# A change to a kernel

A Trainium2 kernel in raw Bass. Each change is traced through the code before it is run; then its result is given, and at the end why.

## The inputs

From the reference program:

~~~python
D_MODEL = 1024
BATCH = 1
SEQ = 256
DEPTH = 2
MLA_HEADS = 4
MLA_NOPE = 128
MLA_ROPE = 64
MLA_V = 128
MLA_Q_RANK = 384
MLA_KV_RANK = 256
ROPE_THETA = 10000.0
DIFF_HEADS = 4
DIFF_QK = 64
DIFF_V = 2 * DIFF_QK
MIX_WIDTH = MLA_HEADS * MLA_V + DIFF_HEADS * DIFF_V
IN_SIZES = (MLA_Q_RANK, MLA_KV_RANK, MLA_ROPE,
            DIFF_HEADS * 2 * DIFF_QK, DIFF_HEADS * 2 * DIFF_QK, DIFF_HEADS * DIFF_V)
IN_COLS = MLA_Q_RANK + MLA_KV_RANK + MLA_ROPE + 3 * DIFF_HEADS * 2 * DIFF_QK
NUM_BUCKETS = 32
MAX_DISTANCE = 128
D_FF_DENSE = 2816
N_EXPERTS = 8
TOP_K = 2
D_FF_EXPERT = 3584
N_DENSE = (DEPTH + 1) // 2
N_MOE = DEPTH // 2
DN_ALPHA = (2 * DEPTH) ** 0.25
DN_BETA = (8 * DEPTH) ** -0.25
BLOCK_Q = 128
PLE_DIM = 256
N_EVEN = (DEPTH + 1) // 2
N_ODD = DEPTH // 2
RG_WIDTH = 512
RG_BLOCKS = 8
RG_BLOCK = RG_WIDTH // RG_BLOCKS
RG_CONV = 4
RG_C = 8.0
ML_HEADS = 4
ML_HEAD_DIM = 128
ML_WIDTH = ML_HEADS * ML_HEAD_DIM
ML_CONV = 4
ML_CHUNK = 64
AT_HEADS = 16
def setup_inputs(seed=0):
    out = dict(first_inputs(seed))
    for name, value in second_inputs(seed + 1).items():
        if name != "x":
            out[name + "_2"] = value
    return out
def setup_inputs(seed=0):
    import zlib
    import numpy as np
    out = dict(_drawn_inputs(seed))
    spreads = {}
    factors = {'mla_q_norm': 8.0,
     'mla_kv_norm': 8.0,
     'diff_lambda': 2.745,
     'diff_norm': 6.262,
     'norm_ple_2': 5.795,
     'rg_b_a_2': 8.0,
     'rg_b_x_2': 8.0,
     'ml_conv_b_2': 7.6,
     'at_q_norm_2': 8.0,
     'at_k_norm_2': 8.0,
     'at_sinks_2': 52.279,
     'ff_conv_b_2': 4.494}
    for name, (base, spread) in spreads.items():
        noise = np.random.default_rng([zlib.crc32(name.encode()), seed]).standard_normal(out[name].shape)
        drawn = base * np.exp(spread * noise) if base else spread * noise
        out[name] = __import__('jax').numpy.asarray(drawn.astype(out[name].dtype))
    for name, factor in factors.items():
        out[name] = (out[name] * factor).astype(out[name].dtype)
    return out
~~~

## The kernel

This version passes the check below. Parts that the changes do not touch are left out, as marked.

~~~python
import math
from contextlib import ExitStack
import numpy as np
import concourse.bass as bass
from concourse import mybir
ALU = mybir.AluOpType
ACT = mybir.ActivationFunctionType
F = mybir.dt.float32
I32 = mybir.dt.int32
FR = mybir.dt.float32r
AX = mybir.AxisListType.X
MUL, ADD, SUB, MAX, MIN = ALU.mult, ALU.add, ALU.subtract, ALU.max, ALU.min
P = 128
CAP = 128
NP = 256 // CAP
NS = 3
NX = 4
# ... lines 18 to 88 left out
    def tick(self, *names):
        self.n += self.step
        self.name(*names)
        return self.sem, self.step
# ... lines 93 to 95 left out
    def of(self, name):
        return self.sem, (self.known.get(name, self.step) if self.draft else self.known[name])
# ... lines 98 to 103 left out
    def add(self, name, src, shape, by="cols", ring=NS):
# ... lines 105 to 197 left out
def program(nc, ctx, d, out, known, draft):
    T, V, A, G, Y = nc.tensor, nc.vector, nc.scalar, nc.gpsimd, nc.sync
# ... lines 200 to 219 left out
    SC = sb("SC", [P, 1024])
    AR = sb("arena", [P, AREA])
# ... lines 222 to 233 left out
    more = Side(sig, "_again", again_loads(d), NS + NX)
# ... lines 235 to 264 left out
    def claim_bank(b, but=()):
# ... lines 266 to 314 left out
    def hi_to(s, n, end=None):
        while s.hi_at < min(n, len(s.w.units) if end is None else end):
# ... lines 317 to 324 left out
    def lo_to(s, n, end=None):
        while s.lo_at < min(n, len(s.w.units) if end is None else end):
# ... lines 327 to 405 left out
    def rsqrt(y, val, x1, hv):
# ... lines 407 to 409 left out
        V.tensor_scalar(y.bitcast(I32), x1.bitcast(I32), -1.0, float(0x5F3759DF), MUL, ADD).then_inc(*dve.tick())
# ... lines 411 to 431 left out
    def dve_scales(name, i, w, inv_n, eps, at=256):
# ... lines 433 to 435 left out
        if not isinstance(eps, (list, float)):
# ... lines 437 to 465 left out
        V.tensor_reduce(nm, L, AX, MAX, negate=True).then_inc(*dve.tick(f"{st}.m{u}"))
# ... lines 467 to 524 left out
        l, which = n // 2, n % 2 + 1
# ... lines 526 to 1396 left out
    SE, GC8 = ar(4096, 2, CAP), ar(4352, 8)
    XE = [x.rearrange("p a b -> p (a b)")[:, 0:8 * CAP].rearrange("p (k c) -> p k c", k=8) for x in XX]
    YE = [x.rearrange("p a b -> p (a b)")[:, 1024:2048] for x in XX]
    ST = [x[:, 4, :] for x in YY]
    HH = [[x[:, k * 512:(k + 1) * 512] for x in (YHf, YLf)] for k in range(2)]
    GU = [[PSM[:, 2 * k + m, :] for m in range(2)] for k in range(2)]
    YB, TB, MB = [PSM[:, 4 + h, :] for h in range(2)], PSM[:, 6, :], PSM[:, 7, :]
    RL, RPOS, RMSK, RGATE, RRANK, RS2 = (SC[:, 512 + 16 * n:528 + 16 * n] for n in range(6))
    PIX, GEFF = SC[:, 1016:1017], SC[:, 908:912]
    XS, YS, G0 = flat(XT[:, 0:4, :]), flat(XT[:, 4:8, :]), ar(4608, 1024)
    BACK = [G0, XS, YS, G0]
    T8, GTT, EQ, RSM = SC[:, 608:624], SC[:, 640:768], SC[:, 768:896], SC[:, 896:920]
    def pe_router():
        ps = claim(2)
        for t in range(2):
            T.wait_ge(*act.of(f"m1ln.k{t}"))
            if t:
                T.wait_ge(*dve.of("m1ln.k1"))
            for k in range(8):
                i = T.matmul(ps[:, t * 8:(t + 1) * 8], XT[:, k, t * P:(t + 1) * P], S("router")[:, k * 8:(k + 1) * 8],
                             start=k == 0, stop=k == 7)
        i.then_inc(*pe.tick("mo.lg"))
        drained(2, (dve, "mo.lg"))
        hold_clock(2 + 1, 4)
        ps = claim(2)
        T.wait_ge(*dve.of("mo.msk"))
        T.matmul(ps[:, 0:8], C("tri"), RMSK[:, 0:8], start=True, stop=True)
        T.matmul(ps[:, 8:16], C("tri"), RMSK[:, 8:16], start=True, stop=False)
        T.matmul(ps[:, 8:16], ones, RMSK[:, 0:8], start=False, stop=True).then_inc(*pe.tick("mo.pos"))
        ps = claim(0)
        T.matmul(ps[:, 0:8], ones, RMSK[:, 0:8], start=True, stop=False)
        T.matmul(ps[:, 0:8], ones, RMSK[:, 8:16], start=False, stop=True).then_inc(*pe.tick("mo.sum"))
        drained(0, (dve, "mo.sum"))
        drained(2, (dve, "mo.pos"))
        hold_clock(3, 3)
    def act_router():
        for t in range(2):
            A.wait_ge(*dve.of(f"m1ln.X{t}"))
            A.activation(ACC[:, t, :], X[:, t, :], ACT.Copy, scale=ALPHA).then_inc(*act.tick(f"mo.acc{t}"))
        A.wait_ge(*dve.of("mo.df"))
        A.activation(RSM[:, 2:4], RSM[:, 0:2], ACT.Exp).then_inc(*act.tick("mo.e"))
    def dve_router():
        ps = pair(2)
        V.wait_ge(*pe.of("mo.lg"))
        V.tensor_copy(RL, ps[:, 0:16]).then_inc(*dve.tick("mo.lg"))
        V.wait_ge(*dve.last())
        g4 = GTT.rearrange("p (t e j) -> p t e j", t=2, e=8)
        e4 = EQ.rearrange("p (t e j) -> p t e j", t=2, e=8)
        rl = RL.rearrange("p (t e) -> p t e", t=2)
        lj, le = rl.unsqueeze(2).to_broadcast([P, 2, 8, 8]), rl.unsqueeze(3).to_broadcast([P, 2, 8, 8])
        V.tensor_tensor(e4, lj, le, ALU.is_equal).then_inc(*dve.tick())
        V.tensor_tensor(g4, lj, le, ALU.is_gt).then_inc(*dve.tick())
        V.wait_ge(*dve.last())
        V.tensor_tensor(e4, e4, C("tri8").rearrange("p (e j) -> p e j", e=8).unsqueeze(1).to_broadcast([P, 2, 8, 8]), MUL
                        ).then_inc(*dve.tick())
        V.wait_ge(*dve.last())
        V.tensor_tensor(g4, g4, e4, ADD).then_inc(*dve.tick())
        V.wait_ge(*dve.last())
        V.tensor_reduce(RRANK, GTT.rearrange("p (n j) -> p n j", j=8), AX, ADD).then_inc(*dve.tick("mo.rank"))
        V.wait_ge(*dve.last())
        V.tensor_scalar(RMSK, RRANK, 2.0, None, ALU.is_lt).then_inc(*dve.tick("mo.msk"))
        for t in range(2):
            V.max(T8[:, t * 8:(t + 1) * 8], RL[:, t * 8:(t + 1) * 8]).then_inc(*dve.tick("mo.t8"))
        V.wait_ge(*dve.last())
        tv = T8.rearrange("p (t e) -> p t e", t=2)
        V.tensor_tensor(RSM[:, 0:2], tv[:, :, 1], tv[:, :, 0], SUB).then_inc(*dve.tick("mo.df"))
        V.wait_ge(*pe.of("mo.pos"))
        V.tensor_copy(RPOS, ps[:, 0:16]).then_inc(*dve.tick("mo.pos"))
        V.wait_ge(*dve.last())
    def dve_gates():
        V.wait_ge(*act.of("mo.e"))
        V.tensor_scalar(RSM[:, 4:6], RSM[:, 2:4], 1.0, None, ADD).then_inc(*dve.tick())
        V.wait_ge(*dve.last())
        V.reciprocal(RSM[:, 4:6], RSM[:, 4:6]).then_inc(*dve.tick())
        V.wait_ge(*dve.last())
        V.tensor_tensor(RSM[:, 6:8], RSM[:, 4:6], RSM[:, 2:4], MUL).then_inc(*dve.tick())
        V.tensor_scalar(RGATE, RRANK, 0.0, None, ALU.is_equal).then_inc(*dve.tick())
        V.tensor_scalar(RS2, RRANK, 1.0, None, ALU.is_equal).then_inc(*dve.tick())
        V.wait_ge(*dve.last())
        for t in range(2):
            r = slice(t * 8, (t + 1) * 8)
            V.tensor_scalar(RGATE[:, r], RGATE[:, r], RSM[:, 4 + t:5 + t], None, MUL).then_inc(*dve.tick())
            V.wait_ge(*dve.last())
            V.scalar_tensor_tensor(RGATE[:, r], RS2[:, r], RSM[:, 6 + t:7 + t], RGATE[:, r], MUL, ADD).then_inc(*dve.tick("mo.gate"))
# ... lines 1481 to 1487 stand in the diff
        def each(x):
            return x.rearrange("p (r t e) -> p r t e", r=2, t=2)
        kept, at, both, row = EQ[:, 0:16], EQ[:, 16:32], EQ[:, 32:64], EQ[:, 64:96]
        back, in7, to, in8, spare = (EQ[:, 96 + 4 * n:100 + 4 * n] for n in range(5))
        te = "p (t e) -> p t e"
        V.tensor_scalar(kept, RPOS, float(CAP), None, ALU.is_lt).then_inc(*dve.tick())
        V.scalar_tensor_tensor(at.rearrange(te, t=2), C("iota")[:, 0:8].unsqueeze(1).to_broadcast([P, 2, 8]), 128.0,
                               RPOS.rearrange(te, t=2), MUL, ADD).then_inc(*dve.tick())
        V.tensor_scalar(spare, C("iota")[:, 0:4], 128.0, 1024.0, MUL, ADD).then_inc(*dve.tick())
        V.wait_ge(*dve.last())
        for r in range(2):
            V.scalar_tensor_tensor(both[:, 16 * r:16 * r + 16], RRANK, float(r), kept, ALU.is_equal, MUL).then_inc(*dve.tick())
        V.tensor_scalar(spare, spare, PIX, None, ADD).then_inc(*dve.tick())
        V.wait_ge(*dve.last())
        for r in range(2):
            V.tensor_tensor(row[:, 16 * r:16 * r + 16], both[:, 16 * r:16 * r + 16], at, MUL).then_inc(*dve.tick())
        V.wait_ge(*dve.last())
        yield
        rt = "p (r t) -> p r t"
        for x, y, n in ((back, row, 7), (in7, both, 7), (to, row, 8), (in8, both, 8)):
            V.tensor_reduce(x.rearrange(rt, r=2), each(y)[:, :, :, 0:n], AX, ADD).then_inc(*dve.tick())
        V.wait_ge(*dve.last())
        V.tensor_tensor(in8, in8, spare, MUL).then_inc(*dve.tick())
        V.tensor_tensor(to, to, spare, ADD).then_inc(*dve.tick())
        V.tensor_tensor(GEFF, in7, RSM[:, 4:8], MUL).then_inc(*dve.tick("mo.geff"))
        V.wait_ge(*dve.last())
        V.tensor_tensor(to, to, in8, SUB).then_inc(*dve.tick())
        V.wait_ge(*dve.last())
        V.tensor_copy(IDX[:, 0:4], to).then_inc(*dve.tick())
        V.tensor_copy(IDX[:, 4:8], back).then_inc(*dve.tick("mo.idx"))
    def pool_rows():
        for e in range(1, 8):
            G.wait_ge(*dve.of(f"f0.hl{e}"))
            G.dma_start(XD[128 * e:128 * e + 128, :], d["x"][128 * (e % 2):128 * (e % 2) + 128, :]).then_inc(*filled.tick("all"))
    def pool_experts():
        G.wait_ge(*filled.of("all"))
        G.wait_ge(*dve.of("mo.idx"))
        for n in range(4):
            G.indirect_dma_start(out=XD, out_offset=bass.IndirectOffsetOnAxis(ap=IDX[:, n:n + 1], axis=0),
                                 in_=X[:, n % 2, :], in_offset=None).then_inc(*sent.tick("all"))
        G.wait_ge(*sent.of("all"))
        for e in range(1, 8):
            if e > 1:
                G.wait_ge(*pe.of(f"xe{e - 1}.1"))
            G.dma_start(XS, XD[128 * e:128 * e + 128, :]).then_inc(*rows_in.tick(e))
            G.wait_ge(*act.of(f"y{e - 1}.1"))
            G.dma_start(YD[128 * e - 128:128 * e, :], YS).then_inc(*rows_out.tick(e - 1))
        G.wait_ge(*rows_out.of(6))
        for n in range(4):
            if n == 1:
                G.wait_ge(*pe.of("xe7.1"))
            if n == 3:
                G.wait_ge(*dve.of("back0"))
            G.indirect_dma_start(out=BACK[n], out_offset=None, in_=YD,
                                 in_offset=bass.IndirectOffsetOnAxis(ap=IDX[:, 4 + n:5 + n], axis=0)
                                 ).then_inc(*back_in[n].tick(n))
    def gather_bank(e, b):
        return YB[1] if (e, b) == (0, 1) else MB
    def scatter_bank(e, n):
        return bk(n) if e == 7 else MB
    def by_matrix(s, e):
        return s is more or e == 7
    def pe_experts(s):
        mb = []
        def take_mb():
            for z, name in mb:
                T.wait_ge(*z.of(name))
        def prepare(e):
            T.wait_ge(*dve.of("mo.gate"))
            T.wait_ge(*s.dve.of(f"sel{e}"))
            take_mb()
            for t in range(2):
                T.transpose(MB[:, t * P:(t + 1) * P], SE[:, t, :], ident)
            for t in range(2):
                i = T.matmul(MB[:, 256:257], SE[:, t, :], RGATE[:, t * 8 + e:t * 8 + e + 1], start=t == 0, stop=t == 1)
            i.then_inc(*s.pe.tick(f"st{e}"))
            mb[:] = [(s.act, f"st{e}")]
        def gather(e, b):
            to = gather_bank(e, b)
            if to is MB:
                take_mb()
            if s is main and e:
                T.wait_ge(*rows_in.of(e))
                for k in range(4):
                    i = T.transpose(to[:, k * CAP:(k + 1) * CAP], XS[:, (4 * b + k) * P:(4 * b + k + 1) * P], ident)
            else:
                for k in range(4):
                    for t in range(2):
                        i = T.matmul(to[:, k * CAP:(k + 1) * CAP], X[:, t, (4 * b + k) * P:(4 * b + k + 1) * P], SE[:, t, :],
# ... lines 1577 to 1672 left out
        for i in range(4):
            drained(i, (s.dve, "end"))
    def act_experts(s):
        end = s.w.moe_end[1]
# ... lines 1677 to 1692 left out
        for e in range(8):
            for j in range(7):
                hi_to(s, s.w.un[f"g{e}.{j}.1"][1] + NU, end)
# ... lines 1696 to 1703 left out
                hi_to(s, s.w.un[f"u{e}.{j}.1"][1] + NU, end)
                if j == 4 and e < 7 and by_matrix(s, e + 1):
                    hi_to(s, s.w.un[f"d{e}.{j - 1}.1"][1] + NU, end)
# ... lines 1707 to 1709 left out
            hi_to(s, s.w.un[f"d{e}.5.0"][1] + NU, end)
            turned(e, 6)
            hi_to(s, s.w.un[f"d{e}.5.1"][1] + NU, end)
            if e < 7:
                gathered(e + 1, 1)
            hi_to(s, s.w.un[f"d{e}.6.1"][1] + NU, end)
# ... lines 1716 to 1724 left out
    def dve_experts(s, o):
        end = s.w.moe_end[1]
        def select(e):
# ... lines 1728 to 1732 left out
            for t in range(2):
                n, io = t * 8 + e, C("iota")[:, o:o + CAP]
# ... lines 1735 to 1746 left out
            if not by_matrix(s, e):
                V.tensor_tensor(HT[(e + j) % 2], TH[(e + j) % 2], GU[(e + j) % 2][1], MUL).then_inc(*s.dve.tick(f"h{e}.{j}"))
                return
            if j == 0:
                V.wait_ge(*s.act.of(f"st{e}"))
            V.scalar_tensor_tensor(HT[(e + j) % 2], TH[(e + j) % 2], GC8[:, e:e + 1], GU[(e + j) % 2][1], MUL, MUL
                                   ).then_inc(*s.dve.tick(f"h{e}.{j}"))
        def scattered(e, n):
            t, h = n // 2, n % 2
            a = ACC[:, t, h * 512:(h + 1) * 512]
            V.wait_ge(*s.pe.of(f"sc{e}.{n}"))
            if s is main:
                V.wait_ge(*dve.of(f"back{2 + t}"))
            elif e > 0:
                V.wait_ge(*s.dve.of(f"sc{e - 1}.{n}"))
            V.tensor_tensor(a, a, scatter_bank(e, n), ADD).then_inc(*s.dve.tick(f"sc{e}.{n}"))
        def given(e):
            for h in range(2):
                V.wait_ge(*s.act.of(f"y{e}.{h}"))
                V.tensor_tensor(YE[1][:, h * 512:(h + 1) * 512], YB[h], YE[0][:, h * 512:(h + 1) * 512].bitcast(F), SUB
                                ).then_inc(*s.dve.tick(f"y{e}.{h}"))
        def returned(n):
            t = n % 2
            V.wait_ge(*back_in[n].of(n))
            V.wait_ge(*act.of(f"mo.acc{t}"))
            if n > 1:
                V.wait_ge(*dve.of(f"back{n - 2}"))
            V.scalar_tensor_tensor(ACC[:, t, :], BACK[n], GEFF[:, n:n + 1], ACC[:, t, :], MUL, ADD).then_inc(*dve.tick(f"back{n}"))
        places = dve_places()
        select(0)
        if s is main:
            dve_gates()
        gathered(0, 0)
        gathered(0, 1)
        for e in range(8):
            for j in range(7):
                lo_to(s, s.w.un[f"g{e}.{j}.1"][1] + NU, end)
                if j:
                    turned(e, j - 1)
                if e > 0 and j in (1, 2) and by_matrix(s, e - 1):
                    scattered(e - 1, 2 * j - 2)
                lo_to(s, s.w.un[f"u{e}.{j}.1"][1] + NU, end)
                hidden(e, j)
                if e > 0 and j in (1, 2) and by_matrix(s, e - 1):
                    scattered(e - 1, 2 * j - 1)
                if s is main and e == 0 and j in (1, 2):
                    next(places, None)
                if s is main and e == 7 and 1 < j < 6:
                    returned(j - 2)
                if j == 3 and e < 7 and by_matrix(s, e + 1):
                    select(e + 1)
                if s is main and (e, j) == (1, 3):
                    read_flag(V)
            if e < 7:
                gathered(e + 1, 0)
            lo_to(s, s.w.un[f"d{e}.5.0"][1] + NU, end)
            turned(e, 6)
            lo_to(s, s.w.un[f"d{e}.5.1"][1] + NU, end)
            if e < 7:
                gathered(e + 1, 1)
            lo_to(s, s.w.un[f"d{e}.6.1"][1] + NU, end)
            if e < 7 and by_matrix(s, e):
                given(e)
        def last():
            given(7)
            for n in (0, 2, 1, 3):
                scattered(7, n)
            s.dve.name("end")
        return last
    second = {}
    def read_flag(eng):
        eng.wait_ge(*dve.of("mo.flag"))
        second[eng.engine] = eng.value_load(FL[0:1, 1:2])
    def again(eng, body):
        eng.wait_ge(*dve.of("end"))
        with eng.If(second[eng.engine] == 1):
            body()
            eng.wait_ge(*more.dve.of("end"))
    def again_dve(last):
        at = dve.n
        with V.If(second[V.engine] == 1):
            last()
            dve_experts(more, CAP)()
        dve.n = at
        with V.Else():
            last()
    N2 = SC[:, 0:48].rearrange("p (t n) -> p t n", t=2)
    NM0, NM0D = flat(XT[:, 0:4, :]), ar(2048, 2, 128)
    def pe_out():
        pe_vector("nm0", 2)
        pe_vector("nf0", 0)
        pe_vector("np0", 1)
        hold_clock(7, 9)
        Z = ar(0, 2, 1024)
        for b in range(2):
            for t in range(2):
                ps = take(4 + 2 * t + b)
                T.wait_ge(*dve.of(f"nm0.z{t}{b}"))
                T.wait_ge(*dve.of("nm0.d"))
                for k in range(4):
                    x = T.matmul(ps[:, k * P:(k + 1) * P], Z[:, t, (4 * b + k) * P:(4 * b + k + 1) * P], NM0D[:, t, :],
                                 start=True, stop=True)
                x.then_inc(*pe.tick(f"nm0.T{t}{b}"))
                empties(4 + 2 * t + b, (dve, f"nm0.x{t}{b}"), (act, f"nm0.k{t}{b}"))
    def act_out():
        act_vector("nm0", 2, NM0)
        for t in range(2):
            for h in range(2):
                act_square("nm0", ar(8192, 2, 1024), t, h, of(dve, "moln.X"))
        hi_to(main, un["hy.xr0"][1] + 1)
        act_vector("nf0", 0, GAIN["nf0"])
        act_vector("np0", 1, GAIN["np0"])
        for b in range(2):
            for t in range(2):
                A.wait_ge(*pe.of(f"nm0.T{t}{b}"))
                A.activation(XH[:, 4 * b:4 * b + 4, t * P:(t + 1) * P], heads(bk(4 + 2 * t + b), 4), ACT.Copy
                             ).then_inc(*act.tick(f"nm0.h{t}{b}"))
        for b in range(2):
            for t in range(2):
                A.wait_ge(*dve.of(f"nm0.x{t}{b}"))
                A.activation(XT[:, 4 * b:4 * b + 4, t * P:(t + 1) * P], heads(bk(4 + 2 * t + b), 4), ACT.Copy
                             ).then_inc(*act.tick(f"nm0.k{t}{b}", "nm0.k"))
    def dve_out():
        var, y, x1, hv, v = (N2[:, :, n] for n in (13, 14, 15, 16, 20))
        V.wait_ge(*dve.of("end"))
        for t in range(2):
            stats = norm_tiles(t)[0]
            for h in range(2):
                V.bn_stats(stats[:, h, :], half(ACC, t, h)).then_inc(*dve.tick())
        V.wait_ge(*dve.last())
        for t in range(2):
            stats, mv = norm_tiles(t)[0:2]
            V.bn_aggr(mv, stats).then_inc(*dve.tick())
        V.wait_ge(*dve.last())
        V.tensor_scalar(v, var, 1e-5, None, ADD).then_inc(*dve.tick())
        rsqrt(y, v, x1, hv)
        V.wait_ge(*dve.last())
        V.wait_ge(*ln_in.of(("ln", 3)))
        for t, h in ((0, 0), (0, 1), (1, 0), (1, 1)):
            c = slice(h * 512, (h + 1) * 512)
            x = half(X, t, h)
            V.scalar_tensor_tensor(x, half(ACC, t, h), N2[:, t, 12:13], LG[:, 0, c], SUB, MUL).then_inc(*dve.tick())
            V.wait_ge(*dve.last())
            V.scalar_tensor_tensor(x, x, N2[:, t, 14:15], LG[:, 1, c], MUL, ADD).then_inc(*dve.tick(f"moln.X{t}{h}"))
        V.wait_ge(*act.of("nm0.v"))
        V.wait_ge(*dve.last())
        for h in range(2):
            for t in range(2):
                dve_gain("nm0", ar(0, 2, 1024), t, h, NM0)
        for t in range(2):
            V.wait_ge(*act.of(f"nm0.sq{t}"))
        V.scalar_tensor_tensor(v, N2[:, :, 18], 1e-6, N2[:, :, 19], ADD, ADD).then_inc(*dve.tick())
        rsqrt(y, v, x1, hv)
        V.wait_ge(*dve.last())
        for t in range(2):
            V.tensor_scalar(NM0D[:, t, :], ident, N2[:, t, 14:15], None, MUL).then_inc(*dve.tick("nm0.d"))
        lo_to(main, un["hy.xr0"][1] + 1)
        for b in range(2):
            for t in range(2):
                V.wait_ge(*act.of(f"nm0.h{t}{b}"))
                s = slice(t * P, (t + 1) * P)
                V.tensor_tensor(XL[:, 4 * b:4 * b + 4, s], heads(bk(4 + 2 * t + b), 4), XH[:, 4 * b:4 * b + 4, s].bitcast(F), SUB
                                ).then_inc(*dve.tick(f"nm0.x{t}{b}"))
    XR, GR, QK, GZ, OO = ar(0, 4, 256), ar(1024, 4, 256), ar(2048, 8, 256), ar(5120, 4, 256), ar(5120, 4, 256)
    HV, XC, QC = ar(4096, 2, 512), ar(6144, 4, 256), ar(7168, 8, 256)
    TR, TI, AA = ar(9216, 4, 256), ar(10240, 4, 256), ar(11264, 4, 256)
# ... lines 1913 to 2699 left out
    def of(sem, st):
        return lambda t, h: [(sem, f"{st}{t}{h}")]
    def tensor_program():
# ... lines 2703 to 2715 left out
        again(T, lambda: pe_experts(more))
        for i in range(4):
            drained(i, (dve, "end"))
# ... lines 2719 to 2731 left out
    def scalar_program():
# ... lines 2733 to 2751 left out
        again(A, lambda: act_experts(more))
# ... lines 2753 to 2826 left out
    def sync_program():
# ... lines 2828 to 2830 left out
        again(Y, lambda: load_to(more, len(more.w.loads)))
# ... lines 2832 to 2938 left out
~~~

## The check

Each version is built for the chip and then run in the instruction-level simulator with its race detector on. The run must end, and the outputs must be finite and agree with the reference within bounds. A version can fail by a data race, a semaphore race, a deadlock, NaN or inf, wrong values, a read of memory that it has not written, or a refusal by the build. The simulator fills memory that was never written with NaN and refuses most reads of bytes that still belong to an earlier tile.

## Change 1, to the kernel above

~~~diff
--- before.py
+++ after.py
@@ -1481,7 +1481,7 @@
         V.wait_ge(*pe.of("mo.sum"))
         V.tensor_reduce(RSM[:, 8:9], pair(0)[:, 0:8], AX, MAX).then_inc(*dve.tick("mo.sum"))
         V.wait_ge(*dve.last())
-        V.tensor_scalar(RSM[:, 9:10], RSM[:, 8:9], float(CAP), None, ALU.is_gt).then_inc(*dve.tick())
+        V.tensor_scalar(RSM[:, 9:10], RSM[:, 8:9], 1.0, None, ALU.is_gt).then_inc(*dve.tick())
         V.wait_ge(*dve.last())
         V.tensor_copy(FL[:, 1:2], RSM[:, 9:10]).then_inc(*dve.tick("mo.flag"))
     def dve_places():
~~~

### Trace

1. The diff has one hunk. In `dve_gates` the immediate of the `is_gt` that writes `RSM[:, 9:10]` goes from `float(CAP)` = 128.0 to 1.0. It reads `RSM[:, 8:9]` and feeds `FL[:, 1:2]` and the tick "mo.flag". No buffer, bank, shape, tick or wait is added or removed.

2. Legality: the same VectorE `tensor_scalar`, same fp32 SBUF operands, an fp32 immediate. The build sees the same instruction count, and both arms of every `If` are already emitted.

3. The value compared. `ps = claim(0)` takes `ones`ᵀ·`RMSK[:, 0:8]` plus `ones`ᵀ·`RMSK[:, 8:16]`, the number of tokens per expert. `RMSK` is `RRANK < 2.0`, and ranks are made distinct by the `tri8` tie-break, so each token picks two experts: 256 × 2 = 512 picks over 8 experts. The maximum in `RSM[:, 8:9]` is at least 64. So the new flag is 1 on any input, and every engine with `If(second[...] == 1)` takes the second pass. Whether the old flag was 1 on these inputs needs a count above 128; the factors scale no router weight, so the second pass may be newly executed.

4. Does a second pass with no overflow change values? `again_dve` runs `last()` and then `dve_experts(more, CAP)()`. There `select` uses `C("iota")[:, o:o + CAP]` with o = 128, slots 128..255. `RPOS` is a prefix count within an expert; `kept` is `RPOS < 128` for the first pass, so slots 128..255 are the remainder. An expert with count ≤ 128 has no masked token there. The comparison itself is in lines 1735–1746, which are left out. On the printed lines, `SE` is then zero for such an expert: `gather` gives `X`·`SE` = 0, `MB[:, 256:257]` = `SE`ᵀ·`RGATE` = 0, `hidden` multiplies by `GC8[:, e:e + 1]` = 0, and `scattered` adds 0 to `ACC`. All factors are finite, so no 0·inf arises from zero inputs. An expert that does overflow gets its missing rows once, as with the old threshold.

5. Unwritten reads in the pass? `more` has `by_matrix` true for every e, so `select(0)`, `select(e + 1)` at j = 3 and `prepare(e)` write `SE`, `MB` and, through "st{e}", the gate before `hidden` reads it: `V.wait_ge(*s.act.of(f"st{e}"))` at j = 0. `ACC` was written by "mo.acc{t}". `XS`, `YS`, `BACK`, `IDX` are touched only under `s is main`; `places` is a generator never advanced for `more`.

6. Flag read. `read_flag` does `wait_ge(*dve.of("mo.flag"))` before `value_load(FL[0:1, 1:2])`; on VectorE this sits at (e, j) = (1, 3). The copy into `FL` follows `V.wait_ge(*dve.last())`. Unchanged and ordered.

7. The `ACC` chain across the passes. Main `last()` runs `scattered(7, n)` for n = 0, 2, 1, 3 after "back2"/"back3". In `more`, e = 0 has no wait on the main `sc7.n`; it waits on `more.pe` "sc0.n". Is that read-after-write open? TensorE enters its body only after `eng.wait_ge(*dve.of("end"))`, and `s.dve.name("end")` names the count after the last main `scattered` tick. So `more.pe` "sc0.n" follows the completion of all four adds. For e = 1 … 7 the line `V.wait_ge(*s.dve.of(f"sc{e - 1}.{n}"))` orders each add after the previous one on the same half.

8. Semaphore counts. `dve.n = at` rewinds after the `If` arm, and `Else` repeats `last()`: both arms give the main `dve` semaphore the same increments, 2 from `given(7)` and 4 from `scattered`. Ticks in the second pass go to `s.dve` = `more.dve` in the printed lines, so later counts on `dve` hold. T, A and Y end their arm with `eng.wait_ge(*more.dve.of("end"))`, which `more`'s `last()` meets.

9. PSUM. `MB` reuse is chained by `take_mb()`; `gather_bank(0, 1)` is `YB[1]`, last read by main `given(7)`, before "end". Final `bk(n)` reads finish before `more.dve` "end", which TensorE waits for before later matmuls.

10. After the pass. `dve_out` waits `dve.of("end")` only, then `bn_stats` reads `half(ACC, 0, 0)`, last written by `more`'s "sc7.0". The Trainium skill, "VectorE: DVE Perf Modes", warns that a same-engine read-after-write is not safe by program order alone, and that one intervening VectorE op removes the stale read; three adds intervene for the first half, and the `bn_stats` calls for the later ones. A direct wait on `more.dve` "end" for VectorE is not in the printed lines; `scalar`/vector program lines 2753–2826 are left out. This suspicion stays partly open for the race detector.

11. Weighing: the change certainly forces the second pass, which adds zeros or the correct overflow rows. No printed line gives a certain fault. The riskiest access is the `ACC` read after `more`'s `last()`; the cross-pass adds are closed by `eng.wait_ge(*dve.of("end"))` in `again`. A latent race in the second pass is possible but unshown; the version is expected to pass, only slower.

Verdict before the run: it passes the check (chance of passing: 70 in 100).

### Result

The version failed with a data race.

~~~text
RaceCondition: Single-core race (core 0)
READ(arena) without proper synchronization with prior op WRITE(arena) which is DVE instruction #2238, but this READ is only synchronized with DVE instructions through #2237.
Prior Instruction I-23878 : DVE TensorTensor wait:S[dve_done_again]>=171 out=[dt.float32@arena_set:[[14336, 128], [1, 512]]] in=[dt.float32@arena_set:[[14336, 128], [1, 512]], dt.float32@psum_set:[[4096, 128], [1, 512]]] op=AluOpType.add  update:S[dve_done_again]++1
Current Instruction I-23907 : DVE BNStats wait:S[dve_done]>=575 out=[dt.float32@SC_set:[[1024, 128], [1, 6]]] in=[dt.float32@arena_set:[[14336, 128], [1, 512]]]  update:S[dve_done]++1
~~~

## Trying a fix

Step 10 found this. I-23907 is `bn_stats` on `ACC`, waiting on `dve_done` 575; I-23878, instruction #2238, is `more`'s `scattered(7, 0)`, counted on `dve_done_again`. Intervening adds are no wait. The repair makes VectorE wait for `more`'s "end" inside the `If` arm.

~~~diff
--- before.py
+++ after.py
@@ -1828,4 +1828,5 @@
             last()
             dve_experts(more, CAP)()
+            V.wait_ge(*more.dve.of("end"))
         dve.n = at
         with V.Else():
~~~

The wait counts all of the second pass's VectorE ticks, the four final adds included, before `bn_stats` runs. T, A and Y already end their arms with this wait. It stands inside the `If`, so the `Else` arm cannot hang on it, and it changes no count. The run had reached `bn_stats` without an earlier race. What remains is a hidden fault in later buffer or weight reuse behind left-out lines, which seems unlikely. Chance of passing: 85 in 100.

The patched version passed the check.

The run confirms that the wait at the end of the `If` arm closes the race and that no second fault follows; the patched version was not run on a chip. It cures the reported race by real order and keeps the threshold 1.0. Naming `scattered(7, 0)` and `ACC` rests on left-out buffer places, so it is likely rather than shown. No printed line shows another place to mend.

## Why change 1 failed

For the race detector, a VectorE read of a VectorE write needs a wait or an explicit drain that orders it after that write; the message shows a read that lacks it. Here `dve_out` waits on `dve_done`, while the second pass's adds count on `dve_done_again`. In the passing kernel the flag was likely 0, and the adds of the `Else` arm tick `dve`, whose "end" covers them.

The Trainium skill, "VectorE: DVE Perf Modes", measured that one intervening VectorE op removes the stale read, so likely only the checker objects.

The trace in hindsight. Step 10 reached the pair, then softened it with "three adds intervene for the first half" and left it "partly open". It assumed that the race detector credits intervening ops as the chip measurement does, and that a wait might stand in left-out lines. Step 11 then found that "No printed line gives a certain fault", though `again_dve` and `dve_out` show the gap once the flag is 1.

Step 8 recorded that T, A and Y end their arm with `eng.wait_ge(*more.dve.of("end"))` but did not compare `again_dve`, printed whole, whose `If` arm had no such wait. The kernel also puts a wait before dependent VectorE adds with other ops in between, as in `V.wait_ge(*s.dve.of(f"sc{e - 1}.{n}"))`. The counts of steps 3 and 8 (512, 64, 2 and 4) hold. The trace named no second fault, and the patched version showed none.

To carry over. When a change makes a dormant `If` arm run, check for each engine that every later read of what the arm wrote is ordered after those writes, by a wait that counts them, by an explicit drain where the engine itself wrote them, or through another engine's waits. Under this race detector that holds for VectorE reading its own writes too, whatever ops lie between.
